# A change to a kernel

A Trainium2 kernel in Tile for eight cores. Each change is traced through the code before it is run; then its result is given, and at the end why.

## The inputs

From the reference program:

~~~python
D_MODEL = 2048
BATCH = 1
SEQ = 256
DEPTH = 1
HEAD_DIM = 128
ROPE_THETA = 10000.0
Q_BLOCK = 128
NEG_INF = -1e30
FOX_HEADS = 6
NSA_HEADS = 4
CMP_LEN = 32
CMP_STRIDE = 16
CMP_HIDDEN = 256
SLC_LEN = 64
SLC_TOPN = 16
WIN = 512
SLC_FORCE = 1e4
DSA_HEADS = 6
DSA_KV_RANK = 256
IDX_HEADS = 16
IDX_DIM = 64
IDX_TOPK_MAX = 256
D_FF = ((8 * D_MODEL + 3 * 256 - 1) // (3 * 256)) * 256
PLE_DIM = 256
ALPHA = (2 * DEPTH) ** 0.25
BETA = (8 * DEPTH) ** -0.25
IN_COLS = sum(w for _, w in SPLITS)
kernel_name = 'hybrid_fox_nsa_dsa_deepnorm'
_drawn_inputs = setup_float32
def setup_float32(seed: int = 0) -> dict:
    key = jax.random.key(0)
    ks = jax.random.split(key, 24)
    L, D = DEPTH, D_MODEL
    cw = CMP_LEN * HEAD_DIM
    def nrm(k, shape, s):
        return jax.random.normal(k, shape, jnp.float32) * s
    return {
        'x': nrm(ks[0], (BATCH, SEQ, D), 1.0),
        'p': nrm(ks[1], (DEPTH, BATCH, SEQ, PLE_DIM), 1.0),
        'w_in': nrm(ks[2], (L, D, IN_COLS), D ** -0.5),
        'fox_f_bias': 3.0 + nrm(ks[3], (L, FOX_HEADS), 0.5),
        'nsa_pe_k': nrm(ks[4], (L, CMP_LEN, HEAD_DIM), 0.1),
        'nsa_pe_v': nrm(ks[5], (L, CMP_LEN, HEAD_DIM), 0.1),
        'nsa_cmp_k1': nrm(ks[6], (L, cw, CMP_HIDDEN), cw ** -0.5),
        'nsa_cmp_k2': nrm(ks[7], (L, CMP_HIDDEN, HEAD_DIM), CMP_HIDDEN ** -0.5),
        'nsa_cmp_v1': nrm(ks[8], (L, cw, CMP_HIDDEN), cw ** -0.5),
        'nsa_cmp_v2': nrm(ks[9], (L, CMP_HIDDEN, HEAD_DIM), CMP_HIDDEN ** -0.5),
        'dsa_kv_norm': 1.0 + nrm(ks[10], (L, DSA_KV_RANK), 0.02),
        'dsa_kv_up': nrm(ks[11], (L, DSA_KV_RANK, 2 * HEAD_DIM), DSA_KV_RANK ** -0.5),
        'w_br_fox': nrm(ks[12], (L, FOX_HEADS * HEAD_DIM, D), (FOX_HEADS * HEAD_DIM) ** -0.5),
        'w_br_nsa': nrm(ks[13], (L, NSA_HEADS * HEAD_DIM, D), (NSA_HEADS * HEAD_DIM) ** -0.5),
        'w_br_dsa': nrm(ks[14], (L, DSA_HEADS * HEAD_DIM, D), (DSA_HEADS * HEAD_DIM) ** -0.5),
        'w_out': nrm(ks[15], (L, D, D), BETA * D ** -0.5),
        'ln1_g': 1.0 + nrm(ks[16], (L, D), 0.02),
        'ln1_b': nrm(ks[17], (L, D), 0.02),
        'w_ffn_in': nrm(ks[18], (L, D, 2 * D_FF), BETA * D ** -0.5),
        'w_ffn_out': nrm(ks[19], (L, D_FF, D), BETA * D_FF ** -0.5),
        'ln2_g': 1.0 + nrm(ks[20], (L, D), 0.02),
        'ln2_b': nrm(ks[21], (L, D), 0.02),
        'w_ple_in': nrm(ks[22], (L, PLE_DIM, D), BETA * PLE_DIM ** -0.5),
        'w_ple_gate': nrm(ks[23], (L, D, D), D ** -0.5),
    }
def setup_float32(seed=0):
    import zlib
    import numpy as np
    out = dict(_drawn_inputs(seed))
    spreads = {}
    factors = {'nsa_pe_k': 8.0,
     'nsa_pe_v': 7.818,
     'nsa_cmp_k1': 3.347,
     'nsa_cmp_k2': 3.238,
     'dsa_kv_norm': 8.0,
     'ln1_g': 8.341,
     'ln1_b': 8.123,
     'ln2_g': 8.657,
     'ln2_b': 8.327,
     'fox_f_bias': 3.867}
    for name, (base, spread) in spreads.items():
        noise = np.random.default_rng([zlib.crc32(name.encode()), seed]).standard_normal(out[name].shape)
        drawn = base * np.exp(spread * noise) if base else spread * noise
        out[name] = jnp.asarray(drawn.astype(out[name].dtype))
    for name, factor in factors.items():
        out[name] = (out[name] * factor).astype(out[name].dtype)
    return out
def setup_inputs():
    return {k: jnp.asarray(v).astype(jnp.bfloat16) for k, v in setup_float32(0).items()}
~~~

## The kernel

This version passes the check below. Parts that the changes do not touch are left out, as marked.

~~~python
import numpy as np
import ml_dtypes
import concourse.bass as bass
from concourse import mybir
BF = mybir.dt.bfloat16
F32 = mybir.dt.float32
I32 = mybir.dt.int32
ALU = mybir.AluOpType
ACT = mybir.ActivationFunctionType
AX = mybir.AxisListType
ALL8 = ("core_a", "core_b", "hbm")
NEG = -1e30
ALPHA = 2.0 ** 0.25
S = 256
D = 2048
FF = 704
# ... lines 17 to 28 left out
def _rope(pos, dim):
# ... lines 30 to 34 left out
    cc = np.concatenate([c, c] * reps, 0)
    ss = np.concatenate([-s, s] * reps, 0)
    return cc.astype(np.float32), ss.astype(np.float32)
def _consts():
    bf = np.zeros((128, 1700), np.float32)
    off = {}
# ... lines 41 to 45 left out
        off[name] = (pos, n)
# ... lines 47 to 121 left out
def kernel(tc, ins, outs):
    nc = tc.nc
    out = outs[0]
    pid = nc.sync.partition_id()
    vpid = nc.vector.partition_id()
    cb, off, ccb, cf, ccf, cg = _consts()
# ... lines 128 to 131 left out
    d_ccf = nc.inline_tensor(ccf, name="c_coref32")
    d_slots = nc.inline_tensor(SLOTS, name="c_slots")
    V, A, T, G, SP = nc.vector, nc.scalar, nc.tensor, nc.gpsimd, nc.sync
    with tc.sbuf_pool(name="sb", bufs=1) as sb, tc.psum_pool(name="ps", bufs=8) as ps:
        def sbt(shape, dt, name, tag=None):
            return sb.tile(shape, dt, name=name, tag=tag or name)
        def pst(shape, dt, name):
            return ps.tile(shape, dt, name=name, tag="b")
        bufE = sbt([128, 4128], BF, "bufE")
        e2 = bufE[:, 0:4096].rearrange("p (r j t) -> p r j t", r=8, j=2)
        xT = sbt([128, 16, 256], BF, "xT")
        iq = sbt([128, 8, 32], F32, "iq")
        hs = sbt([64, 8, 15], BF, "hs")
        v1 = sbt([128, 8, 2, 128], BF, "v1")
        q1 = sbt([128, 8, 2, 32], BF, "q1")
# ... lines 147 to 153 left out
        rs = [bufB[:, 2048 * a:2048 * a + 2048].rearrange("p (r j t) -> p r j t", r=8, j=2) for a in range(2)]
        h2all = [bufA[:, 2048 * a:2048 * a + 2048].rearrange("p (r m t) -> p r m t", r=8, m=2) for a in range(2)]
        oal = [xT[:, 8 * a:8 * a + 8, :] for a in range(2)]
# ... lines 157 to 164 stand in the diff
                chain.append(i)
            return i
        cbt = sbt([128, cb.shape[1]], BF, "cbt")
        cft = sbt([128, cf.shape[1]], F32, "cft")
        cgt = sbt([128, cg.shape[1]], BF, "cgt")
        cfx = sbt([128, 432], F32, "cfx")
        flx = sbt([128, 2, 96], F32, "flx")
        xt = sbt([128, 2, D], BF, "xt", tag="xtok")
        xv = ins["x"][0].rearrange("(t p) d -> p t d", p=128)
        win = ins["w_in"][0].rearrange("(k p) c -> p k c", p=128)
        wik = sbt([128, 16, 80], BF, "wik")
        wiq = sbt([128, 2, 16, 128], BF, "wiq", tag="WC")
        wp2 = sbt([128, 16, 256], BF, "wp2", tag="WB")
        wp1 = sbt([128, 16, 256], BF, "wp1", tag="WA")
        wg = [sbt([128, 16, 256], BF, f"wg{b}") for b in range(3)]
        ccbt = sbt([128, 336], BF, "ccbt")
        ccft = sbt([128, 129], F32, "ccft")
# ... lines 182 to 184 left out
        kvg = sbt([128, 2], BF, "kvg")
        kup = sbt([128, 2, 256], BF, "kup")
        fb = sbt([6, 1], BF, "fb")
# ... lines 188 to 192 left out
        wfi = sbt([128, 16, 2, FF], BF, "wfi")
        ET = mybir.EngineType
        MS = tc.manual_schedule(engines={ET.PE, ET.DVE, ET.Activation, ET.SP, ET.Pool})
        with tc.collective(replica_groups=[list(range(8))], shared_outs=shared, sems=22) as cc, MS:
            sems = list(cc.sems)
            def bcast(sem, dst, src, repeat=None, rearrange=None):
                kw = dict(repeat=repeat) if repeat else dict(rearrange=rearrange)
                return cc.remote_dma_broadcast_einops(dst, src, remote_sem=sem, **kw)
            def C(name, p=128):
                o, n = off[name]
                return cbt[0:p, o:o + n]
# ... lines 204 to 210 left out
            A.dma_start(out=xt[:, :, 1024:1536], in_=xv[:, :, 1024:1536])
            A.dma_start(out=xt[:, :, 1536:2048], in_=xv[:, :, 1536:2048])
            A.dma_start(out=wik[:], in_=win[:, :, 5650:5730])
            A.dma_start(out=cbt[:, 128:], in_=d_cb[:, 128:])
            col = [SP.value_load(d_slots[bass.ds(pid, 1), j:j + 1], min_val=0, max_val=11874 - 256) for j in range(4)]
            for h in range(2):
                load(wiq[:, 0, 8 * h:8 * h + 8], win[:, 8 * h:8 * h + 8, bass.ds(col[0], 128)], 0)
# ... lines 218 to 224 stand in the diff
            load(pe[0:32, :], ins["nsa_pe_k"][0], 0)
            load(pe[32:64, :], ins["nsa_pe_v"][0], 0)
            load(kvg[:], ins["dsa_kv_norm"][0].rearrange("(k p) -> p k", p=128), 0)
            load(kup[:], ins["dsa_kv_up"][0].rearrange("(k p) c -> p k c", p=128), 0)
            load(cgt[:], d_cg[:, :], 0)
            for h in range(2):
                load(wiq[:, 1, 8 * h:8 * h + 8], win[:, 8 * h:8 * h + 8, bass.ds(col[3], 128)])
# ... lines 232 to 239 left out
            load(w2[32:64], ins["nsa_cmp_v2"][0].rearrange("(r p) d -> p r d", p=32), 0)
            load_wg(1)
            load_wg(2)
            for i, n in enumerate(["ln1_g", "ln1_b", "ln2_g", "ln2_b"]):
                load(lnr[16 * i:16 * i + 16, :], ins[n][0].rearrange("(k p) -> k p", p=128), 0)
            load(xo[:], xv[:, :, bass.ds(pid * 256, 256)], 0)
            load(pt[:], ins["p"][0, 0].rearrange("(t p) c -> p t c", p=128), 0)
# ... lines 247 to 302 stand in the diff
            gw = pst([128, 4], F32, "gw")
            for hh in range(4):
                T.matmul(gw[32 * hh:32 * hh + 32, :], ziq[64:80, :], cfx[64:80, 416 + 4 * hh:420 + 4 * hh], start=True, stop=True, tile_position=(64, 32 * hh))
# ... lines 306 to 310 left out
            V.tensor_tensor(ikr[:], ikt[:, 0, :], ikt[:, 1, :], ALU.add)
            gws = sbt([128, 4], F32, "gws")
            V.tensor_copy(gws[:], gw[:])
            zk = sbt([128, 2, 256], BF, "zk")
            i_k = 0
# ... lines 316 to 321 stand in the diff
            iqt = sbt([128, 2, 8, 32], F32, "iqt")
            V.tensor_tensor(iqt[:, 0], iq[:], ccft[:, 64:96].unsqueeze(1).broadcast_to([128, 8, 32]), ALU.mult)
# ... lines 324 to 332 stand in the diff
                lo = 64 * hf
                for u in range(2):
                    T.matmul(ip[:, u, :], iqr[lo:lo + 64, 4 * u:4 * u + 4, :], ikr[lo:lo + 64, :], start=True, stop=True, tile_position=(lo, 0))
# ... lines 336 to 352 stand in the diff
            scw = sbt([32, 256], F32, "scw")
            V.tensor_tensor(scw[:], scp[:], ccbt[0:32, 0:256], ALU.add)
            def topk():
                m8 = sbt([32, 8], F32, "m8")
                for _ in range(8):
                    V.max(m8[:], scw[:])
# ... lines 359 to 361 left out
                V.tensor_scalar(scw[:], scw[:], -2.0e38, NEG, ALU.is_gt, ALU.mult)
                yield
                V.tensor_tensor(drhs[0:32, :], scw[:], ccbt[0:32, 0:256], ALU.add)
                yield
            tk_it = topk()
# ... lines 367 to 398 stand in the diff
                for kt in range(16):
                    T.matmul(zpv[:, t, :], xT[:, kt, t * 128:(t + 1) * 128], wiq[:, 1, kt, :], start=(kt == 0), stop=(kt == 15))
            A.copy(zv[:], zpv[:])
            i_v = bcast(sems[3], v1[:], zv[:], repeat="R p t f -> S p R t f")
            kt1 = scr[:, 0:1024].rearrange("p (c a b) -> p c a b", c=2, a=2)
            kt0 = scr[:, 1024:1536].rearrange("p (a b) -> p a b", a=2)
            tk()
# ... lines 406 to 448 stand in the diff
            T.matmul(qrp[:], C("perm128"), q1r, start=True, stop=True)
            kdr = sbt([128, 256], BF, "kdr")
            tk()
            V.tensor_tensor(kdr[:].rearrange("p (t k) -> p t k", t=2), kt0[:, 0, :].rearrange("p (t k) -> p t k", t=2), rb[:], ALU.mult)
            qt = sbt([128, 2, 10, 32], F32, "qt")
            tk()
# ... lines 455 to 465 left out
            cc.wait_inc(sems[3], i_v, acquire=[v1[:]])
# ... lines 467 to 480 left out
            fa = sbt([6, 2, 256], F32, "fa")
# ... lines 482 to 504 left out
            def strans(pe_, P, n, name, ev):
                tp = pst([128, n, 2, P], BF, name + "tp")
                for i in range(n):
                    for kt in range(2):
                        T.transpose(tp[:, i, kt, :], pe_[:, i, kt * 128:(kt + 1) * 128], C("ident", P)[:, 0:P])
                pT = sbt([128, n, 2, P], BF, name + "pT")
                ev(pT[:], tp[:])
                return pT
            tk()
# ... lines 514 to 523 stand in the diff
                T.matmul(ds_[:, i, :], qr[:, 3 * i:3 * i + 3, :], kdr[:], start=False, stop=True)
            nmD = smax(ds_, 96, 2, "ds")
            pD, smD = sexp(ds_, nmD, 96, 2, "ds")
# ... lines 527 to 544 left out
            A.activation(hx[:, 2], hx[:, 1], ACT.Tanh, scale=0.7978845608028654)
            V.reciprocal(smD[:], smD[:])
            snorm(pD, smD, 2)
            hsnd = sbt([64, 15], BF, "hsnd")
            V.scalar_tensor_tensor(hsnd[:], hx[:, 2], 1.0, hx[:, 0], ALU.add, ALU.mult)
# ... lines 550 to 556 stand in the diff
            oT = sbt([128, 16, 32], BF, "oT")
            od = pst([128, 2, 96], F32, "od")
            for i in range(2):
                for kt in range(2):
                    T.matmul(od[:, i, :], vd[:, kt, :], pTd[:, i, kt, :], start=(kt == 0), stop=(kt == 1))
            A.copy(oT[:, 10:16, :].rearrange("p h q -> p (h q)"), od[:].rearrange("p a b -> p (a b)"))
            i_d = bcast(sems[5], oD, oT[:, 10:16, :], repeat="R p h q -> S p R h q")
# ... lines 564 to 569 left out
            i_f = bcast(sems[6], oF, oT[:, 0:6, :], repeat="R p h q -> S p R h q")
            cc.wait_inc(sems[4], i_h, acquire=[hs[:]])
# ... lines 572 to 582 left out
            T.matmul(kcr[:], C("perm128"), kcs[:], start=True, stop=True)
            kct = sbt([128, 2, 15], F32, "kct")
            V.tensor_tensor(kct[:, 0, :], kcs[:], cgt[:, 512:527], ALU.mult)
            V.tensor_tensor(kct[:, 1, :], kcr[:], cgt[:, 527:542], ALU.mult)
            kcc = sbt([128, 15], BF, "kcc")
            V.tensor_tensor(kcc[:], kct[:, 0, :], kct[:, 1, :], ALU.add)
# ... lines 589 to 594 stand in the diff
            csm = sbt([128, 1], F32, "csm")
            A.activation(cpe[:], csc[:], ACT.Exp, bias=cnm[:], accum_out=csm[:])
            V.reciprocal(csm[:], csm[:])
            V.tensor_scalar(cpe[:], cpe[:], csm[:], gsg[:, 0:1], ALU.mult, ALU.mult)
            ctp = pst([15, 128], BF, "ctp")
            T.transpose(ctp[:], cpe[:], C("ident"))
            cpT = sbt([15, 128], BF, "cpT")
            V.tensor_copy(cpT[:], ctp[:])
            on = pst([128, 128], F32, "on")
            for i in range(2):
# ... lines 605 to 613 stand in the diff
            for n, o, cnt in [("w_br_dsa", 10, 6), ("w_br_fox", 0, 6), ("w_br_nsa", 6, 4)]:
                v = ins[n][0].rearrange("(h p) c -> p h c", p=128)
                for h in range(0, cnt, cnt // 2):
                    load(wbr[:, o + h:o + h + cnt // 2], v[:, h:h + cnt // 2])
            wo = sbt([128, 16, 256], BF, "wo", tag="WA")
            wov = ins["w_out"][0].rearrange("(k p) c -> p k c", p=128)
            for i in range(4):
                load(wo[:, 4 * i:4 * i + 4], wov[:, 4 * i:4 * i + 4])
            wfiv = ins["w_ffn_in"][0].rearrange("(k p) c -> p k c", p=128)
# ... lines 623 to 629 stand in the diff
            wfo = [t[:, i] for t in (wfA, wfB, wfC) for i in range(2)]
            G.memset(wfC[64:128, 1, :], 0.0)
            for k in range(6):
                n = 128 if k < 5 else 64
                for hh in range(2):
                    load(wfo[k][0:n, hh * 1024:hh * 1024 + 1024], ins["w_ffn_out"][0, k * 128:k * 128 + n, hh * 1024:hh * 1024 + 1024])
            wpg = sbt([128, 16, 256], BF, "wpg", tag="wg0")
# ... lines 637 to 643 left out
            lno = sbt([128, 4, 2], F32, "lno")
            V.tensor_copy(lno[:], lnc[:, :, bass.ds(vpid * 2, 2)])
            cc.wait_inc(sems[5], i_d, acquire=[oD])
            cc.wait_inc(sems[6], i_f, acquire=[oF])
            cc.wait_inc(sems[7], i_n, acquire=[oN])
# ... lines 649 to 652 left out
            for a in range(2):
                for b, o_, lo, cnt in ((2, oD, 10, 6), (0, oF, 0, 6), (1, oN, 6, 4)):
# ... lines 655 to 662 left out
                    if b == 1:
                        V.tensor_tensor(mb[:, a], mx[:, a], mt_[:, a], ALU.add)
                        i_m[a] = bcast(sems[8 + a], mall[a], mb[:, a], repeat="R p m t -> S p R m t")
# ... lines 666 to 685 left out
            for a in range(2):
                cc.wait_inc(sems[8 + a], i_m[a], acquire=[mall[a]])
            onesf = sbt([8, 128], F32, "onesf", tag="drhs")
            G.memset(onesf[:], 1.0)
            hb = sbt([128, 2, 2, 128], BF, "hb", tag="zs0")
            def ln_send(h, gi, a, dst, sem, ext, nm, defer=False):
                hsd = sbt([128, 2, 130], BF, f"hsd{a}", tag=("fxp", "nsp")[a])
                n = 130 if ext else 128
                if ext:
                    V.tensor_copy(hsd[:, :, 128], lno[:, gi, :])
                    V.tensor_copy(hsd[:, :, 129], lno[:, gi + 1, :])
                for m in range(2):
                    V.tensor_scalar(hsd[:, m, 0:128], h[:, m, :], lno[:, gi, m:m + 1], None, ALU.mult)
                i1 = bcast(sems[sem], dst, hsd[:, :, 0:n], repeat="R p m t -> S p R m t")
                if defer:
                    return i1, None
                return i1, ln_stat_send(h, a, sem, nm)
            def ln_stat_send(h, a, sem, nm):
                A.copy(hb[:, 0], h)
                A.activation(hb[:, 1], h, ACT.Square)
                sp_ = pst([1, 2, 128], F32, "sp_")
                for m in range(2):
                    T.matmul(sp_[:], C("ones")[:, 0:1], hb[:, :, m, :], start=(m == 0), stop=(m == 1))
                ss = sbt([1, 256], F32, f"ss{a}", tag=("zik", "iqr")[a])
                V.tensor_copy(ss[:], sp_[:].rearrange("p a b -> p (a b)"))
                return bcast(sems[sem + 2], st[nm][:], ss[:], repeat="R p f -> S (R p) f")
            hp1 = sbt([128, 2, 2, 128], F32, "hp1", tag="iqt")
            i_l = []
            for a in range(2):
                op_ = pst([128, 2, 128], F32, "op_")
                for m in range(2):
                    for kt in range(16):
                        T.matmul(op_[:, m, :], wo[:, kt, m * 128:(m + 1) * 128], mall[a][:, kt // 2, kt % 2, :], start=(kt == 0), stop=(kt == 15))
                V.scalar_tensor_tensor(hp1[:, a], op_[:], 0.5, ax[:, a], ALU.mult, ALU.add)
# ... lines 720 to 726 stand in the diff
            ah = sbt([128, 2, 2, 128], F32, "ah", tag="cft")
            ag = sbt([128, 2, 2], F32, "ag")
            V.tensor_scalar(ag[:], lno[:, 0:2, :], ALPHA, None, ALU.mult)
            def ln1_stats(a):
                cc.wait_inc(sems[12 + a], i_l[a][1], acquire=[st[a][:]])
                sp_ = pst([128, 2, 128], F32, "stp")
                T.matmul(sp_[:], onesf[:], st[a][:].rearrange("p (a b) -> p a b", a=2), start=True, stop=True)
                V.tensor_scalar(mu1[:, a], sp_[:, 0, :], 1.0 / D, None, ALU.mult)
                V.tensor_tensor(rs1[:, a], mu1[:, a], mu1[:, a], ALU.mult)
                V.scalar_tensor_tensor(rs1[:, a], sp_[:, 1, :], 1.0 / D, rs1[:, a], ALU.mult, ALU.subtract)
                A.activation(rs1[:, a], rs1[:, a], ACT.Sqrt, bias=eps6[:, 1:2])
                V.reciprocal(rs1[:, a], rs1[:, a])
# ... lines 739 to 744 left out
            def ffn_in(a, i):
                n = 130 if a == 0 else 128
                p = pst([128, 2, 130], F32, "fp")
                if i < 5:
                    for ab in range(2):
                        for kt in range(16):
                            T.matmul(p[:, ab, 0:n], wfi[:, kt, ab, i * 128:(i + 1) * 128], hall[a][:, kt // 2, kt % 2, :], start=(kt == 0), stop=(kt == 15))
                else:
                    for kt in range(16):
                        T.matmul(p[:, 0, 0:n], wft[:, kt], hall[a][:, kt // 2, kt % 2, :], start=(kt == 0), stop=(kt == 15))
                ftmp[a, i] = p
            pend = []
            def ffn_act(a, i):
                p = ftmp.pop((a, i))
                nn = 2 if i < 5 else 1
                if a == 0:
                    V.tensor_copy(cd[:, i, 0:nn], p[:, 0:nn, 128:130])
                    if i == 5:
                        V.tensor_copy(cdx[:], p[64:128, 0, 128:130])
                u = sbt([128, 2, 128], F32, f"u{i % 2}", tag=("ikr", "iqr")[i % 2])
                sa = sbt([128, 128], BF, f"sa{i % 2}")
                mu = mu1[:, a]
                if i < 5:
                    for ab in range(2):
                        V.scalar_tensor_tensor(u[:, ab], mu, cd[:, i, ab, 0:1], p[:, ab, 0:128], ALU.mult, ALU.subtract)
                    V.tensor_tensor(u[:], u[:], rs1[:, a].unsqueeze(1).broadcast_to([128, 2, 128]), ALU.mult)
                    A.activation(sa[:], u[:, 0], ACT.Silu, scale=-1.0, bias=cd[:, i, 0, 1:2])
                else:
                    V.scalar_tensor_tensor(u[:, 0], mu, cd[:, i, 0, 0:1], p[:, 0, 0:128], ALU.mult, ALU.subtract)
                    V.tensor_tensor(u[:, 0], u[:, 0], rs1[:, a], ALU.mult)
                    V.tensor_copy(u[0:64, 1], u[64:128, 0])
                    A.activation(sa[0:64], u[0:64, 0], ACT.Silu, scale=-1.0, bias=cd[0:64, 5, 0, 1:2])
                ffn_flush()
                pend.append((a, i, u, sa))
# ... lines 779 to 785 left out
            def own_h1(a):
                for m in range(2):
                    V.tensor_tensor(ah[:, a, m, :], hp1[:, a, m, :], mu1[:, a], ALU.subtract)
                    V.tensor_tensor(ah[:, a, m, :], ah[:, a, m, :], rs1[:, a], ALU.mult)
                    V.tensor_scalar(ah[:, a, m, :], ah[:, a, m, :], ag[:, 0, m:m + 1], ag[:, 1, m:m + 1], ALU.mult, ALU.add)
            fsd = sbt([128, 2, 16, 128], BF, "fsd", tag="xtok")
            def ffn_out(a):
                for q in range(4):
                    p = pst([128, 4, 128], F32, "fo")
                    for mm in range(4):
                        m = 4 * q + mm
                        for k in range(6):
                            T.matmul(p[:, mm, :], wfo[k][:, m * 128:(m + 1) * 128], act[:, a, k, :], start=(k == 0), stop=(k == 5))
                    (V.tensor_copy if q % 2 == 0 else A.copy)(fsd[:, a, 4 * q:4 * q + 4, :], p[:])
                return bcast(sems[14 + a], rs[a], fsd[:, a].rearrange("p (s j) t -> p s j t", j=2), rearrange="R p S j t -> S p R j t")
# ... lines 801 to 815 stand in the diff
            A.copy(lng[:, :, 32], lnc[:, 3])
            def ple_cd():
# ... lines 818 to 851 stand in the diff
                V.tensor_scalar(res[:, a], prs[a][:].rearrange("p m f -> p (m f)"), c[:, 0:1], c[:, 2:3], ALU.subtract, ALU.mult)
# ... lines 853 to 868 stand in the diff
            ov = out[0].rearrange("(r a i) d -> a r i d", a=2, i=16)
            def emit_out(a, inc):
                cc.wait_inc(sems[20 + a], inc, acquire=[oal[a]])
                SP.dma_start(out=ov[a], in_=oal[a].rearrange("p r c -> p (r c)"))
            i_r = [None, None]
# ... lines 874 to 918 stand in the diff
~~~

## The check

Each version is built for the chip and then run in the instruction-level simulator with its race detector on. The run must end, and the outputs must be finite and agree with the reference within bounds. A version can fail by a data race, a semaphore race, a deadlock, NaN or inf, wrong values, a read of memory that it has not written, or a refusal by the build. The simulator fills memory that was never written with NaN and refuses most reads of bytes that still belong to an earlier tile. Tile gives a tile its slot at its first write; tiles of one tag take their slots in the order in which the code first writes them, while other ready work may be reordered; a deadlock over slots is found when the kernel is built.

## Change 1, to the kernel above

~~~diff
--- before.py
+++ after.py
@@ -157,8 +157,10 @@
         st = [sbt([8, 256], F32, f"st{i}") for i in range(4)]
         shared = [t[:] for t in (bufE, iq, hs, v1, q1, bufA, bufB, xT, *st)]
         chain = []
-        def load(out, in_, depth=3, eng=None):
+        def load(out, in_, depth=3, eng=None, after=None):
             i = (eng or SP).dma_start(out=out, in_=in_)
+            if after is not None:
+                tc.add_manual_dep(i.ins, after.ins.name, mybir.DependencyInfo(mybir.DependencyClass.Sync, mybir.DependencyReason.DATA), reason="load after send")
             if depth:
                 if len(chain) >= depth:
                     tc.add_manual_dep(i.ins, chain[-depth].ins.name, mybir.DependencyInfo(mybir.DependencyClass.Sync, mybir.DependencyReason.DATA), reason="load throttle")
@@ -218,7 +220,57 @@
             for h in range(2):
                 load(wp2[:, 8 * h:8 * h + 8], win[:, 8 * h:8 * h + 8, bass.ds(col[1], 256)], 0)
             load(cft[:], d_cf[:, :], 0)
-            load(ccft[:], d_ccf[bass.ds(pid, 1)].rearrange("o p c -> (o p) c"), 0)
+            zero = sbt([128, 256], BF, "zero", tag="zv")
+            G.memset(zero[:], 0.0)
+            frhs = sbt([128, 256], F32, "frhs")
+            mrhs = sbt([128, 256], BF, "mrhs")
+            drhs = sbt([128, 256], BF, "drhs")
+            one6 = sbt([6, 256], F32, "one6")
+            eps6 = sbt([128, 2], F32, "eps6")
+            G.memset(eps6[:, 0:1], 1e-6)
+            G.memset(eps6[:, 1:2], 1e-5)
+            G.memset(drhs[:], 0.0)
+            G.memset(mrhs[:], 0.0)
+            G.memset(one6[:], 1.0)
+            o_, _ = off["perm64"]
+            G.tensor_copy(cfx[:], cbt[:, o_:o_ + 432])
+            o_, _ = off["foxL0"]
+            G.tensor_copy(flx[:].rearrange("p a b -> p (a b)"), cbt[:, o_:o_ + 192])
+            wup = pst([128, 256], F32, "wup")
+            def warm(n):
+                for _ in range(n):
+                    T.matmul(wup[:], zero[:, 0:128], zero[:], start=True, stop=True)
+            warm(6)
+            for c in range(4):
+                pp = pst([128, 4, 256], BF, "pp")
+                for k in range(4):
+                    for t in range(2):
+                        kt = c * 4 + k
+                        T.transpose(pp[:, k, t * 128:(t + 1) * 128], xt[:, t, kt * 128:(kt + 1) * 128], C("ident"))
+                V.tensor_copy(xT[:, c * 4:c * 4 + 2, :], pp[:, 0:2])
+                A.copy(xT[:, c * 4 + 2:c * 4 + 4, :], pp[:, 2:4])
+                warm(3)
+            def proj(w, m=128):
+                zp = pst([m, 256], F32, "zp")
+                for kt in range(16):
+                    T.matmul(zp[:], w(kt), xT[:, kt, :], start=(kt == 0), stop=(kt == 15))
+                return zp
+            th = sbt([128, 3, 2, 2, 128], BF, "th")
+            def gate(b, m):
+                zp = proj(lambda kt: wg[b][:, kt, m * 128:(m + 1) * 128])
+                for a in range(2):
+                    A.activation(th[:, b, a, m, :].rearrange("p (r i) -> p r i", i=16), zp[:].rearrange("p (r a i) -> p r a i", a=2, i=16)[:, :, a, :], ACT.Tanh, scale=0.5)
+            SC = 128.0 ** -0.5
+            zkp = proj(lambda kt: wik[:, kt, :], 80)
+            zik = sbt([80, 256], F32, "zik")
+            V.tensor_copy(zik[:], zkp[:])
+            ziq = sbt([80, 32], F32, "ziq")
+            V.tensor_copy(ziq[64:80, :], zik[64:80, bass.ds(vpid * 32, 32)])
+            zp = proj(lambda kt: wiq[:, 0, kt, :])
+            zs0 = sbt([128, 8, 32], F32, "zs0")
+            zs0_ev = A.copy(zs0[:].rearrange("p s f -> p (s f)"), zp[:])
+            i_iq = bcast(sems[0], iq[:], zs0[:], rearrange="R p S f -> S p R f")
+            load(ccft[:], d_ccf[bass.ds(pid, 1)].rearrange("o p c -> (o p) c"), 0, after=zs0_ev)
             load(ccbt[:], d_ccb[bass.ds(pid, 1)].rearrange("o p c -> (o p) c"), 0)
             for h in range(4):
                 load(wp1[:, 4 * h:4 * h + 4], win[:, 4 * h:4 * h + 4, bass.ds(col[2], 256)])
@@ -247,56 +299,12 @@
             load(wpi[:], ins["w_ple_in"][0].rearrange("(k p) c -> p k c", p=128), 0)
             for i, n in enumerate(["ln2_g", "ln2_b"]):
                 load(lgb[:, i, :], ins[n][:, bass.ds(pid * 256, 256)].broadcast_to([128, 256]), 0)
-            zero = sbt([128, 256], BF, "zero", tag="zv")
-            G.memset(zero[:], 0.0)
-            frhs = sbt([128, 256], F32, "frhs")
-            mrhs = sbt([128, 256], BF, "mrhs")
-            drhs = sbt([128, 256], BF, "drhs")
-            one6 = sbt([6, 256], F32, "one6")
-            eps6 = sbt([128, 2], F32, "eps6")
-            G.memset(eps6[:, 0:1], 1e-6)
-            G.memset(eps6[:, 1:2], 1e-5)
-            G.memset(drhs[:], 0.0)
-            G.memset(mrhs[:], 0.0)
-            G.memset(one6[:], 1.0)
-            o_, _ = off["perm64"]
-            G.tensor_copy(cfx[:], cbt[:, o_:o_ + 432])
-            o_, _ = off["foxL0"]
-            G.tensor_copy(flx[:].rearrange("p a b -> p (a b)"), cbt[:, o_:o_ + 192])
-            wup = pst([128, 256], F32, "wup")
-            def warm(n):
-                for _ in range(n):
-                    T.matmul(wup[:], zero[:, 0:128], zero[:], start=True, stop=True)
-            warm(9)
-            for c in range(4):
-                pp = pst([128, 4, 256], BF, "pp")
-                for k in range(4):
-                    for t in range(2):
-                        kt = c * 4 + k
-                        T.transpose(pp[:, k, t * 128:(t + 1) * 128], xt[:, t, kt * 128:(kt + 1) * 128], C("ident"))
-                V.tensor_copy(xT[:, c * 4:c * 4 + 2, :], pp[:, 0:2])
-                A.copy(xT[:, c * 4 + 2:c * 4 + 4, :], pp[:, 2:4])
-                warm(4 if c < 3 else 3)
-            def proj(w, m=128):
-                zp = pst([m, 256], F32, "zp")
-                for kt in range(16):
-                    T.matmul(zp[:], w(kt), xT[:, kt, :], start=(kt == 0), stop=(kt == 15))
-                return zp
-            th = sbt([128, 3, 2, 2, 128], BF, "th")
-            def gate(b, m):
-                zp = proj(lambda kt: wg[b][:, kt, m * 128:(m + 1) * 128])
-                for a in range(2):
-                    A.activation(th[:, b, a, m, :].rearrange("p (r i) -> p r i", i=16), zp[:].rearrange("p (r a i) -> p r a i", a=2, i=16)[:, :, a, :], ACT.Tanh, scale=0.5)
-            SC = 128.0 ** -0.5
-            zkp = proj(lambda kt: wik[:, kt, :], 80)
-            zik = sbt([80, 256], F32, "zik")
-            V.tensor_copy(zik[:], zkp[:])
-            ziq = sbt([80, 32], F32, "ziq")
-            V.tensor_copy(ziq[64:80, :], zik[64:80, bass.ds(vpid * 32, 32)])
-            zp = proj(lambda kt: wiq[:, 0, kt, :])
-            zs0 = sbt([128, 8, 32], F32, "zs0")
-            A.copy(zs0[:].rearrange("p s f -> p (s f)"), zp[:])
-            i_iq = bcast(sems[0], iq[:], zs0[:], rearrange="R p S f -> S p R f")
+            fbf = sbt([6, 2], F32, "fbf")
+            kvgf = sbt([128, 2], F32, "kvgf")
+            kupg = sbt([128, 2, 256], BF, "kupg")
+            dgf = sbt([128, 2, 128], F32, "dgf", tag="zik")
+            onesF = sbt([128, 128], F32, "onesF")
+            G.memset(onesF[:], 1.0)
             ikp = pst([128, 2, 256], F32, "ikp")
             T.matmul(ikp[:, 0, :], DUP[0:64], zik[0:64, :], start=True, stop=True)
             T.matmul(ikp[:, 1, :], PDUP[0:64], zik[0:64, :], start=True, stop=True)
@@ -316,6 +324,9 @@
             zp = proj(lambda kt: wp2[:, kt, 0:128])
             A.copy(zk[:, 0], zp[:])
             i_k += bcast(sems[1], e2[:, :, 0, :], zk[:, 0], repeat="R p f -> S p R f")
+            zp = proj(lambda kt: wp2[:, kt, 128:256])
+            A.copy(zk[:, 1], zp[:])
+            i_k += bcast(sems[1], e2[:, :, 1, :], zk[:, 1], repeat="R p f -> S p R f")
             cc.wait_inc(sems[0], i_iq, acquire=[iq[:]])
             iqp = pst([128, 8, 32], F32, "iqp")
             T.matmul(iqp[:], PERM64, iq[:], start=True, stop=True)
@@ -324,9 +335,20 @@
             V.tensor_tensor(iqt[:, 1], iqp[:], ccft[:, 96:128].unsqueeze(1).broadcast_to([128, 8, 32]), ALU.mult)
             iqr = sbt([128, 8, 32], F32, "iqr")
             V.tensor_tensor(iqr[:], iqt[:, 0], iqt[:, 1], ALU.add)
-            zp = proj(lambda kt: wp2[:, kt, 128:256])
-            A.copy(zk[:, 1], zp[:])
-            i_k += bcast(sems[1], e2[:, :, 1, :], zk[:, 1], repeat="R p f -> S p R f")
+            G.tensor_copy(mrhs[0:32, :], ccbt[0:32, 0:256])
+            G.tensor_copy(frhs[0:32, :], ccbt[0:32, 0:256])
+            G.tensor_copy(fbf[:, 0:1], fb[:])
+            G.tensor_scalar(fbf[:, 1:2], fb[:], -1.0, None, ALU.mult)
+            G.tensor_copy(kvgf[:], kvg[:])
+            for k in range(2):
+                G.tensor_scalar(kupg[:, k], kup[:, k], kvgf[:, k:k + 1], None, ALU.mult)
+            zq = sbt([128, 2, 8, 32], BF, "zq")
+            i_q = 0
+            def qproj(j):
+                zp = proj(lambda kt: wp1[:, kt, j * 128:(j + 1) * 128])
+                A.activation(zq[:, j].rearrange("p s f -> p (s f)"), zp[:], ACT.Copy, scale=SC)
+                return bcast(sems[2], q1[:, :, j, :], zq[:, j], rearrange="R p S f -> S p R f")
+            i_q += qproj(0)
             isc = scr[:, 0:1024].rearrange("p (t k) -> p t k", t=4)
             for hf in range(2):
                 ip = pst([128, 2, 256], F32, "ip")
@@ -336,17 +358,16 @@
                 for u in range(2):
                     t = 2 * hf + u
                     V.tensor_scalar(isc[:, t, :], ip[:, u, :], 0.0, gws[:, t:t + 1], ALU.max, ALU.mult)
-            zq = sbt([128, 2, 8, 32], BF, "zq")
-            i_q = 0
-            def qproj(j):
-                zp = proj(lambda kt: wp1[:, kt, j * 128:(j + 1) * 128])
-                A.activation(zq[:, j].rearrange("p s f -> p (s f)"), zp[:], ACT.Copy, scale=SC)
-                return bcast(sems[2], q1[:, :, j, :], zq[:, j], rearrange="R p S f -> S p R f")
-            i_q += qproj(0)
-            pep = pst([128, 64], BF, "pep")
-            T.transpose(pep[:], pe[:], C("ident", 64)[:, 0:64])
-            pes = sbt([128, 2, 32], BF, "pes")
-            A.copy(pes[:].rearrange("p a b -> p (a b)"), pep[:])
+            cc.wait_inc(sems[1], i_k, acquire=[e2])
+            krp2 = pst([128, 2, 256], F32, "krp2")
+            T.matmul(krp2[:], C("perm128"), e2[:, 5:7, 0, :], start=True, stop=True)
+            kdp = pst([128, 256], F32, "kdp")
+            for k in range(2):
+                T.matmul(kdp[:], kupg[:, k, 0:128], e2[:, 4, k, :], start=(k == 0), stop=(k == 1))
+            kds = sbt([128, 256], BF, "kds")
+            A.copy(kds[:], kdp[:])
+            sq = sbt([128, 2, 256], BF, "sq")
+            A.activation(sq[:], e2[:, 4], ACT.Square)
             scp = pst([32, 256], F32, "scp")
             for t in range(4):
                 T.matmul(scp[:], ISEL, isc[:, t, :], start=(t == 0), stop=(t == 3))
@@ -367,32 +388,21 @@
             def tk(n=1):
                 for _ in range(n):
                     next(tk_it, None)
+            krp = pst([128, 256], F32, "krp")
+            T.matmul(krp[:], C("perm128"), kds[:], start=True, stop=True)
             zp1 = proj(lambda kt: wp1[:, kt, 128:256])
-            cc.wait_inc(sems[1], i_k, acquire=[e2])
-            kupg = sbt([128, 2, 256], BF, "kupg")
-            kvgf = sbt([128, 2], F32, "kvgf")
-            A.copy(kvgf[:], kvg[:])
-            for k in range(2):
-                A.activation(kupg[:, k], kup[:, k], ACT.Copy, scale=kvgf[:, k:k + 1])
             A.activation(zq[:, 1].rearrange("p s f -> p (s f)"), zp1[:], ACT.Copy, scale=SC)
             i_q += bcast(sems[2], q1[:, :, 1, :], zq[:, 1], rearrange="R p S f -> S p R f")
-            sq = sbt([128, 2, 256], BF, "sq")
-            A.activation(sq[:], e2[:, 4], ACT.Square)
-            krp2 = pst([128, 2, 256], F32, "krp2")
-            T.matmul(krp2[:], C("perm128"), e2[:, 5:7, 0, :], start=True, stop=True)
-            kdp = pst([128, 256], F32, "kdp")
-            for k in range(2):
-                T.matmul(kdp[:], kupg[:, k, 0:128], e2[:, 4, k, :], start=(k == 0), stop=(k == 1))
-            kds = sbt([128, 256], BF, "kds")
-            A.copy(kds[:], kdp[:])
-            vdp = pst([128, 2, 128], F32, "vdp")
+            pep = pst([128, 64], BF, "pep")
+            T.transpose(pep[:], pe[:], C("ident", 64)[:, 0:64])
+            pes = sbt([128, 2, 32], BF, "pes")
+            A.copy(pes[:].rearrange("p a b -> p (a b)"), pep[:])
             ssp = pst([128, 2], F32, "ssp")
             for t in range(2):
                 for k in range(2):
-                    T.matmul(vdp[:, t, :], e2[:, 4, k, t * 128:(t + 1) * 128], kupg[:, k, 128:256], start=(k == 0), stop=(k == 1))
-            for t in range(2):
-                for k in range(2):
                     T.matmul(ssp[:, t:t + 1], sq[:, k, t * 128:(t + 1) * 128], C("ones")[:, 0:1], start=(k == 0), stop=(k == 1))
+            rr = sbt([128, 2, 2], F32, "rr2")
+            A.activation(rr[:, 0], ssp[:], ACT.Sqrt, bias=eps6[:, 0:1], scale=1.0 / 256.0)
             zv = sbt([128, 2, 128], BF, "zv")
             zpv = pst([128, 2, 128], F32, "zpv")
             for t in range(2):
@@ -406,43 +416,38 @@
             V.tensor_tensor(kt1[:, 0], e2[:, 5:7, 0, :], cgt[:, 0:256].unsqueeze(1).broadcast_to([128, 2, 256]), ALU.mult)
             tk()
             V.tensor_tensor(kt1[:, 1], krp2[:], cgt[:, 256:512].unsqueeze(1).broadcast_to([128, 2, 256]), ALU.mult)
-            krp = pst([128, 256], F32, "krp")
-            T.matmul(krp[:], C("perm128"), kds[:], start=True, stop=True)
-            rr = sbt([128, 2, 2], F32, "rr2")
-            A.activation(rr[:, 0], ssp[:], ACT.Sqrt, bias=eps6[:, 0:1], scale=1.0 / 256.0)
-            tk()
-            V.tensor_tensor(kt0[:, 0, :], kds[:], cgt[:, 0:256], ALU.mult)
+            tk()
+            V.tensor_tensor(kt0[:, 0, :], kdp[:], cgt[:, 0:256], ALU.mult)
+            tk()
+            V.tensor_tensor(kt0[:, 1, :], krp[:], cgt[:, 256:512], ALU.mult)
             tk()
             ksw = sbt([128, 2, 256], BF, "ksw")
             V.tensor_tensor(ksw[:], kt1[:, 0], kt1[:, 1], ALU.add)
             tk()
-            V.tensor_tensor(kt0[:, 1, :], krp[:], cgt[:, 256:512], ALU.mult)
+            V.tensor_tensor(kt0[:, 0, :], kt0[:, 0, :], kt0[:, 1, :], ALU.add)
             tk()
             V.reciprocal(rr[:, 1], rr[:, 0])
             tk()
-            dg = sbt([128, 2, 128], BF, "dg")
             for t in range(2):
-                V.tensor_scalar(dg[:, t], C("ident"), rr[:, 1, t:t + 1], None, ALU.mult)
-            tk()
-            V.tensor_tensor(kt0[:, 0, :], kt0[:, 0, :], kt0[:, 1, :], ALU.add)
+                V.tensor_scalar(dgf[:, t], C("ident"), rr[:, 1, t:t + 1], None, ALU.mult)
+            tk()
+            vdp = pst([128, 2, 128], F32, "vdp")
+            for t in range(2):
+                for k in range(2):
+                    T.matmul(vdp[:, t, :], e2[:, 4, k, t * 128:(t + 1) * 128], kupg[:, k, 128:256], start=(k == 0), stop=(k == 1))
             gate(0, 0)
             vd = sbt([128, 2, 128], BF, "vd")
             for t in range(2):
                 A.activation(vd[:, t], vdp[:, t], ACT.Copy, scale=rr[:, 1, t:t + 1])
             rb = pst([128, 2, 128], F32, "rb")
             for t in range(2):
-                T.matmul(rb[:, t, :], C("ones"), dg[:, t], start=True, stop=True)
+                T.matmul(rb[:, t, :], onesF[:], dgf[:, t], start=True, stop=True)
             vsp = pst([128, 2, 2, 128], BF, "vsp")
             for i in range(2):
                 for kt in range(2):
                     T.transpose(vsp[:, i, kt, :], e2[:, 5 + i, 1, kt * 128:(kt + 1) * 128], C("ident"))
             vsw = sbt([128, 2, 2, 128], BF, "vsw")
             A.copy(vsw[:], vsp[:])
-            A.copy(mrhs[0:32, :], ccbt[0:32, 0:256])
-            A.copy(frhs[0:32, :], ccbt[0:32, 0:256])
-            fbf = sbt([6, 2], F32, "fbf")
-            A.copy(fbf[:, 0:1], fb[:])
-            A.activation(fbf[:, 1:2], fb[:], ACT.Copy, scale=-1.0)
             cc.wait_inc(sems[2], i_q, acquire=[q1[:]])
             qrp = pst([128, 10, 32], F32, "qrp")
             q1r = q1[:, 3:8].rearrange("p r j q -> p (r j) q")
@@ -514,10 +519,10 @@
             nmN = smax(ns_, 128, 2, "ns")
             tk()
             pN, smN = sexp(ns_, nmN, 128, 2, "ns")
+            tk(20)
             V.tensor_tensor(fa[:, 1], fa[:, 1], fa[:, 0], ALU.add)
-            tk()
             V.tensor_tensor_scan(frhs[32:38, :], C("ones", 6)[:, 0:1].broadcast_to([6, 256]), fa[:, 1], 0.0, ALU.mult, ALU.add)
-            tk(9)
+            gate(1, 0)
             ds_ = pst([96, 2, 256], F32, "dsc")
             for i in range(2):
                 T.matmul(ds_[:, i, :], C("rep3"), drhs[:], start=True, stop=False)
@@ -550,7 +555,6 @@
             i_h = bcast(sems[4], hs[:], hsnd[:], repeat="R p f -> S p R f")
             V.reciprocal(smF[:], smF[:])
             snorm(pF, smF, 2)
-            gate(1, 0)
             pTd = strans(pD, 96, 2, "ds", V.tensor_copy)
             pTn = strans(pN, 128, 2, "ns", A.copy)
             pTf = strans(pF, 96, 2, "fx", A.copy)
@@ -589,6 +593,7 @@
             csc = pst([128, 15], F32, "csc")
             T.matmul(csc[:], C("rep4"), ccbt[:, 256:271], start=True, stop=False)
             T.matmul(csc[:], qr[:, 6:10, :], kcc[:], start=False, stop=True)
+            gate(1, 1)
             cnm = sbt([128, 1], F32, "cnm")
             V.tensor_reduce(cnm[:], csc[:], AX.X, ALU.max, negate=True)
             cpe = sbt([128, 15], BF, "cpe")
@@ -605,9 +610,8 @@
                 for kt in range(2):
                     T.matmul(on[:], vsw[:, i, kt, :], pTn[:, i, kt, :], start=(i == 0 and kt == 0), stop=False)
             T.matmul(on[:], vc[:], cpT[:], start=False, stop=True)
-            V.tensor_copy(oT[:, 6:10, :].rearrange("p h q -> p (h q)"), on[:])
+            oN_ev = V.tensor_copy(oT[:, 6:10, :].rearrange("p h q -> p (h q)"), on[:])
             i_n = bcast(sems[7], oN, oT[:, 6:10, :], repeat="R p h q -> S p R h q")
-            gate(1, 1)
             gate(2, 0)
             gate(2, 1)
             wbr = sbt([128, 16, 256], BF, "wbr", tag="WB")
@@ -623,7 +627,7 @@
             for lo, hi, step in ((0, 256, 4), (256, 704, 2)):
                 for ab in range(2):
                     for k in range(0, 16, step):
-                        load(wfi[:, k:k + step, ab, lo:hi], wfiv[:, k:k + step, bass.ds(pid * FF + ab * 5632 + lo, hi - lo)])
+                        load(wfi[:, k:k + step, ab, lo:hi], wfiv[:, k:k + step, bass.ds(pid * FF + ab * 5632 + lo, hi - lo)], after=oN_ev if (lo, ab, k) == (0, 0, 0) else None)
             wfA = sbt([128, 2, D], BF, "wfA", tag="WC")
             wfB = sbt([128, 2, D], BF, "wfB", tag="wg1")
             wfC = sbt([128, 2, D], BF, "wfC", tag="wg2")
@@ -720,7 +724,6 @@
                 i_l.append([ln_send(hp1[:, a], 0, a, hall[a], 10 + a, a == 0, a, True)[0], None])
                 if a == 1:
                     i_l[0][1] = ln_stat_send(hp1[:, 0], 0, 10, 0)
-            i_l[1][1] = ln_stat_send(hp1[:, 1], 1, 10 + 1, 1)
             mu1 = sbt([128, 2, 128], F32, "mu1", tag="cgt")
             tg = sbt([128, 2, 256], F32, "tg", tag="cfx")
             rs1 = sbt([128, 2, 128], F32, "rs1", tag="kupg")
@@ -801,15 +804,26 @@
             hp2 = sbt([128, 2, 2, 128], F32, "hp2", tag="th")
             identf = sbt([128, 128], F32, "identf", tag="frhs")
             A.copy(identf[:], C("ident"))
-            i_2 = [None, None]
-            def ln2(a, defer):
+            agh = sbt([128, 2, 2, 128], F32, "agh", tag="v1")
+            ngh = sbt([128, 2], F32, "ngh")
+            V.tensor_scalar(ngh[:], lno[:, 2, :], -1.0, None, ALU.mult)
+            def pre_h2(a):
+                for m in range(2):
+                    V.tensor_scalar(agh[:, a, m], ah[:, a, m], lno[:, 2, m:m + 1], None, ALU.mult)
+            rsp = [None, None]
+            def ln2(a):
                 cc.wait_inc(sems[14 + a], i_r[a], acquire=[rs[a]])
-                p = pst([128, 2, 128], F32, "rsum")
+                p = rsp[a] = pst([128, 2, 128], F32, "rsum")
                 for r in range(8):
                     T.matmul(p[:], C("ident"), rs[a][:, r], start=(r == 0), stop=(r == 7))
+                hsd = sbt([128, 2, 130], BF, f"hsd{a}", tag=("fxp", "nsp")[a])
+                for m in range(2):
+                    V.scalar_tensor_tensor(hsd[:, m, 0:128], p[:, m], ngh[:, m:m + 1], agh[:, a, m], ALU.mult, ALU.add)
+                i_2[a][0] = bcast(sems[16 + a], h2all[a], hsd[:, :, 0:128], repeat="R p m t -> S p R m t")
                 V.tensor_tensor(hp2[:, a], ah[:, a], p[:], ALU.subtract)
-                i_2[a] = ln_send(hp2[:, a], 2, a, h2all[a], 16 + a, False, 2 + a, defer)
-            cdr = sbt([1, 2, 256], F32, "cdr", tag="qt")
+            i_2 = [[None, None], [None, None]]
+            cdb = sbt([128, 2, 256], F32, "cdb", tag="qt")
+            cdr = [sbt([1, 256], F32, f"cdr{x}", tag=("scw", "one6")[x]) for x in range(2)]
             lng = sbt([128, 16, 33], BF, "lng", tag="sq")
             G.memset(lng[:], 0.0)
             A.copy(lng[:, :, 0], lnc[:, 2])
@@ -818,34 +832,37 @@
                 p = pst([33, 256], F32, "cdp")
                 for kt in range(16):
                     T.matmul(p[:], lng[:, kt, :], wpg[:, kt, :], start=(kt == 0), stop=(kt == 15))
-                V.tensor_copy(cdr[:, 0], p[0:1, :])
-                V.tensor_copy(cdr[:, 1], p[32:33, :])
+                A.copy(cdr[0][:], p[0:1, :])
+                A.copy(cdr[1][:], p[32:33, :])
+            def ple_cd2():
+                p = pst([128, 2, 256], F32, "cdp2")
+                for x in range(2):
+                    T.matmul(p[:, x], onesf[0:1, :], cdr[x][:], start=True, stop=True)
+                A.copy(cdb[:], p[:])
             res = sbt([128, 2, 256], F32, "res", tag="mt_")
-            row = sbt([1, 2, 2, 128], F32, "row", tag="fa")
-            colst = sbt([128, 2, 4], F32, "colst")
+            wrk = sbt([128, 2, 256], F32, "wrk", tag="fa")
+            colst = sbt([128, 2, 6], F32, "colst")
             prs = [None, None]
             def ln2_stats(a):
+                i_2[a][1] = ln_stat_send(hp2[:, a], a, 16 + a, 2 + a)
                 pr = prs[a] = pst([128, 2, 128], F32, "pr")
                 for m in range(2):
                     T.matmul(pr[:, m, :], hp2[:, a, m, :], identf[:], start=True, stop=True)
+            def ln2_stats2(a):
                 cc.wait_inc(sems[18 + a], i_2[a][1], acquire=[st[2 + a][:]])
                 stt = st[2 + a]
                 pc = pst([128, 2], F32, "pc")
                 for x in range(2):
                     T.matmul(pc[:, x:x + 1], stt[:, 128 * x:128 * x + 128], onesf[:, 0:1], start=True, stop=True)
-                prow = pst([1, 256], F32, "prow")
-                T.matmul(prow[:], onesf[:, 0:1], stt[:], start=True, stop=True)
                 c = colst[:, a]
-                rw = row[:, a]
                 V.tensor_scalar(c[:, 0:1], pc[:, 0:1], 1.0 / D, None, ALU.mult)
-                V.tensor_scalar(rw[:, 0], prow[:, 0:128], -1.0 / D, None, ALU.mult)
                 V.tensor_tensor(c[:, 1:2], c[:, 0:1], c[:, 0:1], ALU.mult)
-                V.tensor_tensor(rw[:, 1], rw[:, 0], rw[:, 0], ALU.mult)
                 V.scalar_tensor_tensor(c[:, 1:2], pc[:, 1:2], 1.0 / D, c[:, 1:2], ALU.mult, ALU.subtract)
-                V.scalar_tensor_tensor(rw[:, 1], prow[:, 128:256], 1.0 / D, rw[:, 1], ALU.mult, ALU.subtract)
                 A.activation(c[:, 1:2], c[:, 1:2], ACT.Sqrt, bias=eps6[:, 1:2])
-                A.activation(rw[:, 1], rw[:, 1], ACT.Sqrt, bias=eps6[0:1, 1:2])
+                V.tensor_scalar(c[:, 4:5], c[:, 0:1], -1.0, None, ALU.mult)
+                V.tensor_scalar(wrk[:, a], cdb[:, 0], c[:, 4:5], None, ALU.mult)
                 V.reciprocal(c[:, 2:3], c[:, 1:2])
+                V.scalar_tensor_tensor(wrk[:, a], cdb[:, 1], c[:, 1:2], wrk[:, a], ALU.mult, ALU.add)
                 V.tensor_scalar(c[:, 3:4], c[:, 2:3], 0.5, None, ALU.mult)
             def ln2_res(a):
                 c = colst[:, a]
@@ -853,16 +870,16 @@
                 V.tensor_tensor(res[:, a], res[:, a], lgb[:, 0], ALU.mult)
                 V.tensor_tensor(res[:, a], res[:, a], lgb[:, 1], ALU.add)
                 V.tensor_tensor(res[:, a], res[:, a], ple[:, a], ALU.add)
+            osd = sbt([128, 2, 256], BF, "osd", tag="zk")
+            pgs = [None, None]
+            def ple_mm(a):
                 cc.wait_inc(sems[16 + a], i_2[a][0], acquire=[h2all[a]])
-            osd = sbt([128, 2, 256], BF, "osd", tag="zk")
+                p = pgs[a] = pst([128, 256], F32, "pg")
+                for kt in range(16):
+                    T.matmul(p[:], h2all[a][:, kt // 2, kt % 2, :], wpg[:, kt, :], start=(kt == 0), stop=(kt == 15))
             def ple_out(a):
-                p = pst([128, 256], F32, "pg")
-                for kt in range(16):
-                    T.matmul(p[:], h2all[a][:, kt // 2, kt % 2, :], wpg[:, kt, :], start=(kt == 0), stop=False)
-                rw = row[:, a]
-                T.matmul(p[:], rw[:, 0], cdr[:, 0], start=False, stop=False)
-                T.matmul(p[:], rw[:, 1], cdr[:, 1], start=False, stop=True)
-                A.activation(tg[:, a], p[:], ACT.Tanh, scale=colst[:, a, 3:4])
+                V.tensor_tensor(wrk[:, a], wrk[:, a], pgs[a][:], ALU.add)
+                A.activation(tg[:, a], wrk[:, a], ACT.Tanh, scale=colst[:, a, 3:4])
                 V.tensor_tensor(tg[:, a], tg[:, a], ple[:, a], ALU.mult)
                 V.tensor_tensor(osd[:, a], tg[:, a], res[:, a], ALU.add)
                 return bcast(sems[20 + a], oal[a], osd[:, a], repeat="R p c -> S p R c")
@@ -874,45 +891,58 @@
             for a in range(2):
                 cc.wait_inc(sems[10 + a], i_l[a][0], acquire=[hall[a]])
             ffn_in(0, 0)
+            i_l[1][1] = ln_stat_send(hp1[:, 1], 1, 10 + 1, 1)
+            ffn_in(0, 1)
             ln1_stats(0)
-            ffn_in(0, 1)
             ffn_act(0, 0)
             ffn_in(0, 2)
-            ln1_stats(1)
             ffn_act(0, 1)
             V.tensor_copy(wft[:, :, 0], wfi[:, :, 0, 640:704])
             V.tensor_copy(wft[:, :, 1], wfi[:, :, 1, 640:704])
-            for i in range(2, 6):
-                if i > 2:
-                    ffn_in(0, i)
-                ffn_act(0, i)
+            ffn_in(0, 3)
+            ffn_act(0, 2)
+            ln1_stats(1)
+            ffn_act(0, 3)
+            ffn_in(0, 4)
+            ffn_act(0, 4)
+            ffn_in(0, 5)
+            ffn_act(0, 5)
             ffn_flush()
             ffn_in(1, 0)
+            ffn_in(1, 1)
             i_r[0] = ffn_out(0)
             ffn_act(1, 0)
             own_h1(0)
-            ffn_in(1, 1)
             ffn_act(1, 1)
+            pre_h2(0)
             ffn_in(1, 2)
             ffn_act(1, 2)
-            ln2(0, True)
             ffn_in(1, 3)
+            ln2(0)
             ffn_act(1, 3)
-            i_2[0] = (i_2[0][0], ln_stat_send(hp2[:, 0], 0, 16, 2))
             ffn_in(1, 4)
+            ln2_stats(0)
             ffn_act(1, 4)
-            ln2_stats(0)
+            ple_cd()
+            own_h1(1)
             ffn_in(1, 5)
             ffn_act(1, 5)
+            ln2_stats2(0)
+            ple_cd2()
             ffn_flush()
+            ple_mm(0)
+            i_r[1] = ffn_out(1)
+            pre_h2(1)
             ln2_res(0)
-            own_h1(1)
-            ple_cd()
             i_o0 = ple_out(0)
-            i_r[1] = ffn_out(1)
             emit_out(0, i_o0)
-            ln2(1, False)
+            warm(8)
+            ln2(1)
+            warm(4)
             ln2_stats(1)
+            warm(6)
+            ln2_stats2(1)
+            ple_mm(1)
             ln2_res(1)
             i_o1 = ple_out(1)
             emit_out(1, i_o1)
~~~

### Trace

1. Hunks in diff order.
 - `load` gains `after`, which adds one dependency.
 - The start-up block (`zero`, `frhs`, `drhs`, `warm`, transposes, `proj`, first `bcast` on `sems[0]`) moves ahead of the `ccft` load, which now follows `zs0_ev`.
 - New SBUF tiles appear: `onesF`, `dgf` (tag `zik`), and `fbf`, `kvgf`, `kupg` made earlier on Pool.
 - The second `zk` half moves ahead of the wait on `sems[0]`. `qproj(0)` and the wait on `sems[1]` also move up.
 - `krp`, `vdp`, `pep`, `rr` and the `kt0` steps are reordered. `kt0` now reads `kdp` from PSUM, and `rb` is formed from fp32 operands.
 - `tk(20)` replaces `tk(9)`, and gates move. A `wfi` load follows `oN_ev`.
 - The second `ln_stat_send` moves.
 - LN2 gains `agh` (tag `v1`), `ngh`, `cdb` (tag `qt`), two `cdr` tiles (tags `scw`, `one6`) and `wrk` (tag `fa`). The `row` path is gone.
 - The tail is reordered, with `warm(8)`, `warm(4)` and `warm(6)` added around `ln2(1)`.

2. `after`: does `zs0_ev` depend on any load queued behind `ccft`? `zs0` comes from `wiq[:, 0]` and `xT`. The `wiq` loads stand before `ccft` on SP, and the printed `xt` loads are on the Activation queue. That closes without a cycle. For `oN_ev`, the awaited copy needs `on`, hence `vsw`, `pTn`, `vc` and `cpT`. The loads behind it are `wfi`, `wfo` and `wpg`, with LN and PLE work later. No printed load feeding `on` stands behind it.

3. Pool preparation: `kvgf` is copied on Pool, then read as a pointer scalar by `G.tensor_scalar(kupg[:, k], ...)`. Both use the same partitions, and all operands are SBUF. `ccbt[0:32]` into `mrhs` and `frhs` is SBUF to SBUF as well. The Trainium skill bars GpSimd from PSUM, and none of these operands is there.

4. `sems[1]`: `i_k` starts at 0 and collects increments from sends in `zk[:, 0]`, `zk[:, 1]` and lines left out. `cc.wait_inc(sems[1], i_k, acquire=[e2])` stands after both printed sends, so its total includes them. `sems[2]` likewise gets `qproj(0)` and the second send before its wait.

5. `dgf` shares tag `zik` with `zik` and later `ss0`. The reads of `zik` are the `ziq` copy and the two `ikp` matmuls, all before the first `dgf` write. `dgf` is read by `rb`, well before `ss0`. The sizes are 1024 bytes each per partition. The order along that tag is sound.

6. `rb` with fp32 `onesF` and fp32 `dgf`: both operands have 128 partitions, output is 128 columns, one bank holds both halves. `onesF` is written by `G.memset(onesF[:], 1.0)`. It is a different name and tag from `onesf`, whose tag is `drhs`.

7. `warm` now has late callers. What does it touch?
`T.matmul(wup[:], zero[:, 0:128], zero[:], start=True, stop=True)`.
`zero = sbt([128, 256], BF, "zero", tag="zv")`, in a pool with `bufs=1`. The other tile of that tag is `zv = sbt([128, 2, 128], BF, "zv")`, since `sbt` uses `tag or name`. Both are 512 bytes per partition and there is one slot.
Early trips: `warm(6)`, then `warm(3)` for c = 0, 1, 2, 3, all before `zv`. Those alone would free the slot in time, as in the passing code, where the printed calls end at c = 3.
Late trips: `warm(8)`, `warm(4)` and `warm(6)` read the same `zero` object after `emit_out(0, i_o0)`. No new memset or new tile separates them.

8. Follow the slot. `G.memset(zero[:])` is the first write in the tag, so `zero` takes the slot. `A.copy(zv[:], zpv[:])` is the first write of `zv` and needs `zero` released. A release depends on all accessors, the last being the third matmul group in the tail. Can the tail run without `zv`? `i_v = bcast(sems[3], v1[:], zv[:], ...)` feeds `cc.wait_inc(sems[3], i_v, acquire=[v1[:]])`. Also, the Activation copy of `zv` precedes `vd`, `vsw`, the gates and every later Activation step in the code's order, and `manual_schedule` names Activation and PE. The PE work before `warm(8)` consumes those results: `od` needs `vd`, `on` needs `vsw`. So the `zv` copy waits for the late matmuls, and they wait for work behind the copy. The cycle closes.

9. Could a second slot or a reload break it? `tc.sbuf_pool(name="sb", bufs=1)` gives none, and no printed line rewrites `zero`. `wup` has the matching stretch in PSUM: it keeps one of the eight `"b"` banks to the tail. Whether seven suffice need not be settled.

10. The tail order raises another question: who writes `cdb` before its first read? `ln2_stats2(0)` executes `V.tensor_scalar(wrk[:, a], cdb[:, 0], c[:, 4:5], ...)`. The only printed writer is `A.copy(cdb[:], p[:])` inside `ple_cd2`, and the calls read `ln2_stats2(0)` then `ple_cd2()`. Half 0 therefore reads `cdb` before it is written. Half 1 comes later and reads written data. This is a second fault, reading unwritten memory, and it lies far after `zv` in the code.

11. Remaining LN2 places. `cdr` tiles are one partition each, and `onesf[0:1, :]` matches as a K = 1 stationary operand. `p[32:33, :]` starts on a quadrant. `hsd` in `ln2` writes columns 0:128 and sends 0:128. `agh` is 2048 bytes in a 4096-byte `v1` slot. `ln_stat_send` for half 1 now follows `ffn_in(0, 0)`, and `ln1_stats(1)` comes later still, so `i_l[1][1]` is set before its wait.

12. Ranking. The `zero`/`zv` cycle is certain on every schedule, since one slot is held by a tile whose last reader depends on the slot's next owner. A slot deadlock is found while the kernel is built, before the simulator could meet the unwritten `cdb`. The `cdb` read would be the failure were the cycle absent, or if the builder objected to it while tracing. The forecast is a deadlock at the first write of `zv`.

Verdict before the run: it deadlocks (chance of passing: 3 in 100).

### Result

The version deadlocked.

~~~text
concourse.bass_interp.DeadlockException: Deadlock detected!
Tile zv_508 (needed by I-542, InstTensorCopy from kernel.py::411) is waiting for a slot of tag 'zv' (without tag= or offset=, a tile's tag is its name) of pool 'sb' (bufs=1); all of that tag's slots are held by zero_196.
If the tiles on a line above must be live at the same time, raise bufs= for their tag or give some of them another tag.
Core 0, ins I-543, InstRemoteDMABroadcastHostgenTriggerAnt from kernel.py::202 deadlocked waiting for instruction I-542, InstTensorCopy from kernel.py::411 to complete in instruction I-543
Core 0, ins I-586, InstActivation from kernel.py::262 deadlocked waiting for instruction I-542, InstTensorCopy from kernel.py::411 to start in instruction I-586
Core 0, ins I-587, InstActivation from kernel.py::262 deadlocked waiting for instruction I-586, InstActivation from kernel.py::262 to start in instruction I-587
Core 0, ins I-589, InstActivation from kernel.py::441 deadlocked waiting for instruction I-587, InstActivation from kernel.py::262 to start in instruction I-589
Core 0, ins I-590, InstActivation from kernel.py::441 deadlocked waiting for instruction I-589, InstActivation from kernel.py::441 to start in instruction I-590
Core 0, ins I-600, InstTensorCopy from kernel.py::450 deadlocked waiting for instruction I-590, InstActivation from kernel.py::441 to start in instruction I-600
Core 0, ins I-601, InstRemoteWaitInc from kernel.py::451 deadlocked waiting for instruction I-543, InstRemoteDMABroadcastHostgenTriggerAnt from kernel.py::202 to start in instruction I-601
Core 0, ins I-603, InstMatmult from kernel.py::454 deadlocked waiting for instruction I-601, InstRemoteWaitInc from kernel.py::451 to complete in instruction I-603
Core 0, ins I-609, InstTensorTensor from kernel.py::460 deadlocked waiting for instruction I-601, InstRemoteWaitInc from kernel.py::451 to complete in instruction I-609
Core 0, ins I-610, InstMatchReplace from kernels/tile_own
~~~

## Trying a fix

Steps 7 and 8 found this: `zero_196` holds the one slot of tag `zv` that `zv_508` needs, because `warm(8)`, `warm(4)` and the last `warm(6)` still read it. Step 10's early read of `cdb` needs mending too. Late operands can be ones that are live anyway; `wpg` is.

~~~diff
--- before.py
+++ after.py
@@ -873,4 +873,8 @@
             osd = sbt([128, 2, 256], BF, "osd", tag="zk")
             pgs = [None, None]
+            def warm_tail(n):
+                wul = pst([128, 256], F32, "wul")
+                for _ in range(n):
+                    T.matmul(wul[:], wpg[:, 0, 0:128], wpg[:, 0, :], start=True, stop=True)
             def ple_mm(a):
                 cc.wait_inc(sems[16 + a], i_2[a][0], acquire=[h2all[a]])
@@ -928,6 +932,6 @@
             ffn_in(1, 5)
             ffn_act(1, 5)
+            ple_cd2()
             ln2_stats2(0)
-            ple_cd2()
             ffn_flush()
             ple_mm(0)
@@ -937,9 +941,9 @@
             i_o0 = ple_out(0)
             emit_out(0, i_o0)
-            warm(8)
+            warm_tail(8)
             ln2(1)
-            warm(4)
+            warm_tail(4)
             ln2_stats(1)
-            warm(6)
+            warm_tail(6)
             ln2_stats2(1)
             ple_mm(1)
~~~

`zero` and `wup` end with the early matmuls, so `zv` and a PSUM bank come free. The late groups read `wpg`, which `ple_mm(1)` needs afterwards, and take short-lived banks; SBUF does not grow. `cdb` is written before its first reader. The main risk is `agh` on tag `v1`, whose earlier tile is in `shared`: if the collective keeps that tile alive, a second slot deadlock appears. PSUM pressure in the reordered middle is a smaller risk. Chance of passing: 72 in 100.

The patched version passed the check.

The run confirms that the three hunks together pass the check, not on a chip; none was tested alone. The patch cures the fault: `zero` is read only by the early groups, and the late warming stays, now on `wpg`. The new bank for each late group is not shown to have been needed, nor is the `cdb` swap by a run of its own. `agh` on tag `v1` caused no deadlock. Nothing of the change is given up.

## Why change 1 failed

Tile releases a slot only after all accessors of its tile, and `sbt` makes a tile's name its tag unless `tag=` is given. With one slot, a reader of the first tile may not depend on the first write of the next.

Before the change the printed `warm` calls all stood before `A.copy(zv[:], zpv[:])`, which protected the shared tag. The tail calls removed that order. That they follow the blocked work in PE's order rests on the code and `manual_schedule`.

The second fault has its own rule: a tile must be written before its first reader in program order, and `cdb` was not. The build stopped at the deadlock, so no run shows what this read would do.

On a chip the slot fault has no counterpart, since the build made no program.

On a chip. The build stops while the instructions are being ordered, so no program exists and nothing reaches a chip.

The trace in hindsight. The forecast was right. Step 8 decided it, and step 9 rightly left the `wup` bank open; no run settles it.

Step 10's second fault is real in the code. The patched version swaps the two calls, so it lacks it; the failing version was never simulated.

There are two slips. In step 2, only the loads of `wiq[:, 0]` stand before `ccft`; those of `wiq[:, 1]` stand behind it, and `zs0` does not read them, so its conclusion stands. In step 4, no line is left out between `i_k = 0` and the wait on `sems[1]`, so `i_k` collects the two `zk` sends alone; the conclusion stands. Steps 2 and 5 rested partly on left-out lines.

To carry over. When a change adds a later use of a tile that shares a one-slot tag, check whether that use now falls after the first write of the tag's next tile and depends on it.
